# A change to a kernel

A Trainium2 kernel in raw Bass. Each change is traced through the code before it is run; then its result is given, and at the end why.

## The inputs

From the reference program:

~~~python
D_MODEL = 1024
BATCH = 1
SEQ = 256
DEPTH = 2
GRID_W = 64
CTX_LEN = 256
RWKV_HEADS = 8
RWKV_HEAD_DIM = 64
RWKV_WIDTH = RWKV_HEADS * RWKV_HEAD_DIM
DECAY_LORA = 64
AAA_LORA = 64
GATE_LORA = 128
N_DIR = 2
GN_EPS = 64e-5
MLA_HEADS = 8
QK_NOPE = 64
QK_ROPE = 32
QK_HEAD = QK_NOPE + QK_ROPE
V_HEAD = 64
MLA_WIDTH = MLA_HEADS * V_HEAD
Q_LORA = 384
KV_LORA = 128
ROPE_AXIS = QK_ROPE // 2
ROPE_THETA = 10000.0
Q_BLOCK = 128
FNO_GROUPS = 8
FNO_GROUP_DIM = 64
FNO_WIDTH = FNO_GROUPS * FNO_GROUP_DIM
N_BRANCH = 3
N_RWKV_IN = 3 * RWKV_WIDTH + N_DIR * DECAY_LORA + N_DIR * AAA_LORA + GATE_LORA
N_MLA_IN = Q_LORA + KV_LORA + QK_ROPE
N_IN = N_RWKV_IN + N_MLA_IN + FNO_WIDTH + N_BRANCH * D_MODEL
IN_SPLITS = (N_RWKV_IN, N_RWKV_IN + N_MLA_IN, N_RWKV_IN + N_MLA_IN + FNO_WIDTH)
FFN_HIDDEN = ((8 * D_MODEL + 3 * 256 - 1) // (3 * 256)) * 256
RMS_EPS = 1e-6
kernel_name = "hybrid_rwkv7_mla_fnet_dit_block"
~~~

The reference program's inputs, by name, type and shape:

~~~text
x: float32 [1, 256, 1024]
c: float32 [1, 1024]
ctx: float32 [1, 256, 1024]
c_ctx: float32 [1024]
w_mod: float32 [2, 1024, 6144]
b_mod: float32 [2, 6144]
g_norm1: float32 [2, 1024]
w_in: float32 [2, 1024, 6048]
mu_prev: float32 [2, 1920]
mu_next: float32 [2, 1920]
w0: float32 [2, 2, 512]
w2: float32 [2, 2, 64, 512]
a0: float32 [2, 2, 512]
a2: float32 [2, 2, 64, 512]
k_k: float32 [2, 512]
k_a: float32 [2, 512]
r_k: float32 [2, 8, 64]
g2: float32 [2, 128, 512]
gn_w: float32 [2, 512]
gn_b: float32 [2, 512]
w_rwkv_o: float32 [2, 512, 1024]
g_cq: float32 [2, 384]
g_ckv: float32 [2, 128]
w_uq: float32 [2, 384, 768]
w_ukv: float32 [2, 128, 1024]
g_qn: float32 [2, 96]
g_kn: float32 [2, 96]
w_mla_o: float32 [2, 512, 1024]
w_fno: float32 [2, 512, 1024]
w_out: float32 [2, 1024, 1024]
g_norm2: float32 [2, 1024]
w_ffn_in: float32 [2, 1024, 5632]
w_ffn_out: float32 [2, 2816, 1024]
~~~

## The kernel

This version passes the check below. Parts that the changes do not touch are left out, as marked.

~~~python
from contextlib import ExitStack
import concourse.bass as bass
import numpy as np
from concourse import mybir
FP32 = mybir.dt.float32
FP32R = mybir.dt.float32r
ACT = mybir.ActivationFunctionType
ALU = mybir.AluOpType
AX = mybir.AxisListType
P = 128
D = 1024
DT = D // P
SEQ = 256
CTX = 256
TOK = CTX + SEQ
DEPTH = 2
GRID_W = 64
HEADS = 8
HD = 64
PAIRS = HEADS // 2
WIDTH = HEADS * HD
NDIR = 2
Z_R, Z_K, Z_V, Z_W, Z_A, Z_G = 0, 4, 8, 12, 13, 14
Z_TILES = 15
N_RWKV_IN = Z_TILES * P
QK_NOPE, QK_ROPE = 64, 32
QK = QK_NOPE + QK_ROPE
VH = 64
# ... lines 29 to 39 left out
KAPPA = float(np.exp(-0.5))
CHUNK = 64
SEG_CHUNKS = SEQ // CHUNK
LEVELS = 6
# ... lines 44 to 49 left out
VEC_AT = {}
# ... lines 51 to 56 left out
def shape_constants():
# ... lines 58 to 79 left out
    for axis, pos in enumerate((t // GRID_W, t % GRID_W)):
# ... lines 81 to 91 left out
    masks = []
    for d in range(NDIR):
        earlier = (lambda a, b: a < b) if d == 0 else (lambda a, b: a > b)
        level = []
        for l in range(LEVELS):
# ... lines 97 to 103 left out
        masks.append(np.concatenate([stack(m) for m in parts], axis=1))
    out["masks"] = np.concatenate(masks, axis=1).astype(f)
    out["eye_heads"] = stack(np.eye(HD)).astype(f)
    return out
class Signal:
# ... lines 109 to 115 left out
    def mark(self, ins):
        self.made += Signal.trips
        return ins.then_inc(self.sem, 1)
# ... lines 119 to 128 left out
def build(nc, ins, out):
    Signal.every = []
    Signal.trips = 1
    with ExitStack() as ctx:
        ctx.enter_context(nc.allow_non_contiguous_dma(reason="two norm vectors as columns"))
        build_in(ctx, nc, ins, out)
def build_in(ctx, nc, ins, out):
    def sb(name, shape):
        return ctx.enter_context(nc.sbuf_tensor(name, shape, FP32))
    def sig(name):
        return Signal(ctx, nc, name)
    X = sb("X", [P, DT, TOK])
    ident = sb("ident", [P, P])
    ones = sb("ones", [P, P])
    head_ones = sb("head_ones", [P, P])
    eye_heads = sb("eye_heads", [P, HD])
    pick_heads = sb("pick_heads", [P, PAIRS, HEADS])
    spread_heads = sb("spread_heads", [HEADS, PAIRS, P])
    rope = sb("rope", [QK, 2 * SEQ + QK])
    pick = sb("pick", [QK, 4 * HEADS])
    masks = sb("masks", [P, NDIR, LEVELS + 3, HD])
    vec_rows = sb("vec_rows", [P, 2, P])
    vec = sb("vec", [P, N_VEC])
    bmod = sb("bmod", [P, N_BMOD])
    silu_c = sb("silu_c", [P, DT, 2])
    mod = sb("mod", [P, 6, DT, 2])
    scale_1 = sb("scale_1", [P, DT, 2])
    scale_2 = sb("scale_2", [P, DT, 2])
    mu_self = sb("mu_self", [P, Z_TILES])
    ka_rest = sb("ka_rest", [P, PAIRS])
    g_head = sb("g_head", [QK, 2])
# ... lines 160 to 167 stand in the diff
    def place(name, at, n, dtype=FP32):
        return nc.alloc_sbuf_tensor_at(name, [P, n], dtype, offset=arena + 4 * at)[:]
    def parts(name, at, tiles, n=TOK):
        return [place(f"{name}_{x}", at + i * tiles * n, tiles * n, FP32R).rearrange("p (k t) -> p k t", t=n)
                for i, x in enumerate(("high", "low"))]
    WORK0 = SLOTS * SLOT
    RING = place("RING", 0, SLOTS * SLOT).rearrange("p (s n) -> p s n", s=SLOTS)
    H0 = arena_n - 2 * DT * TOK
    W0 = H0 - 2 * CHUNKS * CHUNK_W
    WORK_N = arena_n - WORK0
    WORK = place("WORK", WORK0, WORK_N)
    HS = parts("H", H0, DT)
    WS2 = parts("W", W0, CHUNKS, CHUNK_W)
    def carve(mem, at, *shape):
        n = 1
        for s in shape:
            n *= s
        flat = mem[:, at:at + n]
        if len(shape) == 1:
            return flat
        names = "abcd"[:len(shape)]
        return flat.rearrange(f"p ({' '.join(names)}) -> p {' '.join(names)}",
                              **{k: s for k, s in zip(names[1:], shape[1:])})
    def v(name, i):
        at = VEC_AT[name][0] + i
        return vec[:, at:at + 1]
# ... lines 194 to 196 left out
    class Loads:
        def __init__(self, sources):
            self.sources = sources
            self.first = ring["next"]
            self.sent = 0
            ring["next"] += len(sources)
        def start(self, sp, n):
            for i in range(self.sent, n):
                sp.dma_start(self.view(i), self.sources[i]).then_inc(slot_full[(self.first + i) % SLOTS], 16)
# ... lines 206 to 218 left out
        def view(self, i):
            src = self.sources[i]
            k, w = src.shape[1], src.shape[2]
            s = (self.first + i) % SLOTS
            return RING[:, s, 0:k * w].rearrange("p (k w) -> p k w", k=k)
        def arrived(self, pe, i):
            n = self.first + i
            pe.wait_ge(slot_full[n % SLOTS], 16 * (n // SLOTS + 1))
            return self.view(i)
    class Chunks:
# ... lines 229 to 236 left out
        def issue(self, sp, ahead=None):
            last = {load: c for c, (load, *_) in enumerate(self.chunks)}
# ... lines 239 to 245 left out
        def make_high(self, act, c):
            self.loads.arrived(act, self.chunks[c][0])
            high_ready.mark(nc.scalar.activation(self.part(0, c), self.raw(c), ACT.Copy))
# ... lines 249 to 263 left out
        def high_ahead(self, act, before=None):
# ... lines 265 to 269 left out
        def low_ahead(self, dve, before=None):
# ... lines 271 to 307 left out
    def hold(eng, name="pe"):
        eng.sem_inc(waits_passed[name], 1)
# ... lines 310 to 364 left out
    def finish_modulation(dve, session):
        steps = 0
        for a, g in enumerate(session.supers):
            at = slice(16 * g, 16 * (g + 1))
# ... lines 369 to 371 left out
            if g != 1:
                which, dst, name = (1, scale_1, "g_norm1") if g == 0 else (4, scale_2, "g_norm2")
                at = VEC_AT[name][0]
# ... lines 375 to 379 left out
    def load_vectors(pool, l):
        pool.dma_start(vec_rows[0:N_BMOD, 0, :], ins["b_mod"][l].rearrange("(k p) -> k p", p=P)).then_inc(rows_in, 16)
        for name, k in VEC_ROWS:
            at = VEC_AT[name][0]
# ... lines 384 to 386 left out
            pool.dma_start(vec_rows[at:at + k, 1, :], src.rearrange("(k p) -> k p", p=P)).then_inc(rows_in, 16)
        pool.dma_start(w2_sb[:], ins["w2"][l].rearrange("d r c -> (d r) c")).then_inc(small_in, 16)
        pool.dma_start(a2_sb[:], ins["a2"][l].rearrange("d r c -> (d r) c")).then_inc(small_in, 16)
        pool.dma_start(g2_sb[:], ins["g2"][l]).then_inc(small_in, 16)
        pool.dma_start(g_head[:, 0:1], ins["g_qn"][l].rearrange("(a b) -> a b", b=1)).then_inc(small_in, 16)
        pool.dma_start(g_head[:, 1:2], ins["g_kn"][l].rearrange("(a b) -> a b", b=1)).then_inc(small_in, 16)
# ... lines 393 to 416 left out
    def opening(session, ahead):
        with stage() as block:
            @block.sync
            def _(sp):
                sp.dma_start(ident[:], ins["ident"]).then_inc(c_in, 16)
                sp.dma_start(c_rows[0:DT, :], ins["c_ctx"].rearrange("(k p) -> k p", p=P)).then_inc(c_in, 16)
                sp.dma_start(c_rows[DT:2 * DT, :], ins["c"][0].rearrange("(k p) -> k p", p=P)).then_inc(c_in, 16)
                for i in range(MOD_SLOTS):
                    session.load(sp, i)
                sp.dma_start(tokens[:, 0:2], ins["ctx"][0].rearrange("(t p) d -> p t d", p=P)).then_inc(x_in, 16)
                sp.dma_start(tokens[:, 2:4], ins["x"][0].rearrange("(t p) d -> p t d", p=P)).then_inc(x_in, 16)
# ... lines 428 to 430 left out
                for dst, name in CONSTS:
                    sp.dma_start(dst, ins[name]).then_inc(consts_in, 16)
# ... lines 433 to 476 left out
    def norm(scale, shift, t0, ahead, banks, save=False):
# ... lines 478 to 550 left out
    Z = carve(WORK, 0, Z_TILES, TOK)
# ... lines 552 to 598 left out
    INCL = [carve(WORK, F0 + (5 + d) * WIDTH * 4, PAIRS, TOK) for d in range(NDIR)]
# ... lines 600 to 604 left out
    def features(session):
# ... lines 606 to 612 left out
        with stage() as block:
# ... lines 614 to 630 left out
            def _(act):
# ... lines 632 to 653 left out
                for j in range(PAIRS):
                    for d in range(NDIR):
                        act.wait_ge(*gate_ready(NDIR * PAIRS + NDIR * j + d + 1))
                        h_ready.mark(nc.scalar.activation(KD[d][:, j], BB[d][:, j], ACT.Identity, scale=v("k_a", j), bias=ka_rest[:, j:j + 1]))
# ... lines 658 to 660 left out
            def _(pe):
                def gates(n):
# ... lines 663 to 668 left out
                    for d in range(NDIR):
                        product.mark(nc.tensor.matmul(BANK[:, (2 * n + d) % 4], w[of_dir(d), j * P:(j + 1) * P], Z[of_dir(d), z], start=True, stop=True))
                def weights(first, end):
                    for i in range(first, end):
# ... lines 673 to 682 left out
                for t in range(4):
                    last = nc.tensor.transpose(BANK[:, S_BANK, t * HEADS:(t + 1) * HEADS], head_rows[:, t * P:(t + 1) * P], ident[0:HEADS, 0:HEADS])
# ... lines 685 to 689 left out
                for t in range(4):
                    last = nc.tensor.transpose(BANK[0:HEADS, S_BANK, t * P:(t + 1) * P], by_token[:, t], ident[:])
# ... lines 692 to 708 left out
            def _(dve):
                def scan_gates(d, j):
                    dve.wait_ge(*gate_ready(NDIR * j + d + 1))
                    scaled.mark(nc.vector.tensor_tensor_scan(INCL[d][:, j], chunk_start, EXCL[d][:, j], 0.0, ALU.mult, ALU.add))
# ... lines 713 to 721 left out
                for j in range(PAIRS):
                    dve.wait_ge(*merged(j + 1))
                    dve_sig.mark(nc.vector.scalar_tensor_tensor(KK[:, j], Z[:, Z_K + j], v("k_k", j), BANK[:, j], ALU.mult, ALU.mult))
                for j in range(PAIRS):
                    dve.wait_ge(*dve_sig(j + 2))
                    for d in range(NDIR):
                        dve.wait_ge(*h_ready(NDIR * j + d + 1))
                        nc.vector.tensor_tensor(KD[d][:, j], KD[d][:, j], Z[:, Z_K + j], ALU.mult)
# ... lines 730 to 733 left out
    HALF = PAIRS * HD
    free = [(r_flat, 0, SLOTS * SLOT), (WORK, Z_W * TOK, Z_G * TOK), (WORK, WORK_USED, WORK_N)]
    def scratch(*shape):
        n = 1
        for s in shape:
            n *= s
        for i, (mem, at, end) in enumerate(free):
            if at + n <= end:
                free[i] = (mem, at + n, end)
                return carve(mem, at, *shape)
# ... lines 744 to 757 stand in the diff
    LM = [scratch(PAIRS, HD) for _ in range(NDIR)]
    X1 = [scratch(PAIRS, HD) for _ in range(NDIR)]
    WS = [scratch(PAIRS, HD) for _ in range(NDIR)]
    UP, DOWN = slice(0, HD), slice(HD, P)
    s_expo = sig("exponents_ready")
    s_exp = sig("exps_ready")
    s_exp_used = [sig(f"exps_used_{i}") for i in range(2)]
    s_qr = [sig(f"qr_ready_{d}") for d in range(NDIR)]
    s_ops = [sig(f"operands_ready_{d}") for d in range(NDIR)]
    s_qr2 = [sig(f"qr_kept_{d}") for d in range(NDIR)]
    s_gram = [sig(f"gram_{d}") for d in range(NDIR)]
    s_lts = [sig(f"lt_kept_{d}") for d in range(NDIR)]
    s_gram_out = [sig(f"gram_out_{d}") for d in range(NDIR)]
    s_bk_tok = [sig(f"bk_token_major_{d}") for d in range(NDIR)]
    s_v = [sig(f"values_kept_{d}") for d in range(NDIR)]
    s_v_tok = [sig(f"v_token_major_{d}") for d in range(NDIR)]
    s_bk_turned = [sig(f"bk_turned_{d}") for d in range(NDIR)]
    s_v_turned = [sig(f"v_turned_{d}") for d in range(NDIR)]
    s_lm = [sig(f"level_mask_{d}") for d in range(NDIR)]
    s_x1 = [sig(f"x1_product_{d}") for d in range(NDIR)]
    s_x1_out = [sig(f"x1_out_{d}") for d in range(NDIR)]
    s_tx = [sig(f"merge_product_{d}") for d in range(NDIR)]
# ... lines 780 to 800 stand in the diff
            for s in scan_signals:
                sp.sem_inc(s.sem, 1)
                s.made += 1
    Signal.end_stage()
    NL = LEVELS - 1
    N = SEG_CHUNKS
    def lanes(mask):
        return mask.unsqueeze(1).to_broadcast([P, PAIRS, HD])
    STEPS = 2 * N
    def chunk_of(d, i):
        return CHUNK * i if d == 0 else (CHUNK * (N - 1) + (TOK - CHUNK) * i) % TOK
    def scan(context_y):
        y0 = 0 if context_y else N
        def tokens(eng, d, i):
            t = chunk_of(d, i)
            return t if isinstance(i, int) else eng.snap(t, min_val=0, max_val=TOK - CHUNK)
        def run(eng, step):
            for first, end, need_y in ((0, N, context_y), (N, STEPS - 1, True)):
                Signal.trips = end - first
                with eng.Fori(first, end) as i:
                    step(i, need_y, True)
                Signal.trips = 1
            step(STEPS - 1, True, False)
        def level_mask(d, l):
            return masks[:, d, 1 + l]
        def at_step(s, i, k=1, n=0):
            return s.sem, s.base + k * i + n
        first_half = lambda d: slice(HD // 2 * d, HD // 2 * (d + 1))
        later_half = lambda d: first_half(1 - d)
# ... lines 830 to 837 stand in the diff
            def _(pool):
                def operands(i, t, d):
                    pool.wait_ge(*at_step(s_gram[d], i, 3))
                    pool.wait_ge(*at_step(s_bk_tok[d], i))
                    pool.wait_ge(*at_step(s_exp, i, 2, d + 1))
                    hold(pool, "pool")
# ... lines 844 to 855 stand in the diff
                                pool.wait_ge(*at_step(s_lts[d], i, 1, 1))
                            pool.wait_ge(*at_step(s_x1[d], i, NL, l - 1))
                            s_lm[d].mark(nc.gpsimd.tensor_tensor(LM[d], LTS[d], lanes(level_mask(d, l)), ALU.mult))
                        if more and l in (3, 5):
                            d = (l - 3) // 2
                            operands(i + 1, t[d], d)
                pool.wait_ge(*s_init(1))
                for d in range(NDIR):
                    operands(0, chunk_of(d, 0), d)
                y_clear.mark(nc.gpsimd.memset(Y, 0.0))
                run(pool, step)
            @block.scalar
            def _(act):
                def exps(i, t, d):
                    if d == 1:
                        act.wait_ge(*at_step(s_expo, i, 1, 1))
                    act.wait_ge(*at_step(s_ops[d], i))
                    act.wait_ge(*at_step(s_qr[d], i))
                    at = bass.ds(t, CHUNK)
                    e = EXPS[d]
                    excl = EXCL[0][:, :, at] if d == 0 else EXPO[:, 1]
# ... lines 877 to 902 stand in the diff
                            act.wait_ge(*at_step(s_x1[d], i, NL, l))
                            cols = slice(0, HD) if l < NL else first_half(d)
                            s_x1_out[d].mark(nc.scalar.activation(X1[d][:, :, cols], pairs(4 * d + B_L, 0)[:, :, cols], ACT.Copy))
                        if l == 1:
                            bk_token_major(1)
                        if more and l in (2, 4):
                            exps(i + 1, t[l // 2 - 1], l // 2 - 1)
                        if l in (1, 3):
# ... lines 911 to 929 stand in the diff
            @block.vector
            def _(dve):
                def exponents(i, t):
                    at = bass.ds(t, CHUNK)
                    whole = INCL[1][:, :, bass.ds(t + (CHUNK - 1), 1)].to_broadcast([P, PAIRS, CHUNK])
                    dve.wait_ge(*at_step(s_exp, i, 2))
                    hold(dve, "dve")
                    nc.vector.tensor_tensor(EXPO[:, 0], whole, EXCL[1][:, :, at], ALU.subtract)
                    s_expo.mark(nc.vector.tensor_tensor(EXPO[:, 1], whole, INCL[1][:, :, at], ALU.subtract))
                def operands(i, t, d):
                    at = bass.ds(t, CHUNK)
                    e = EXPS[d]
                    dve.wait_ge(*at_step(s_exp, i, 2, d + 1))
                    dve.wait_ge(*at_step(s_gram[d], i, 3))
                    dve.wait_ge(*at_step(s_bk_tok[d], i))
                    hold(dve, "dve")
                    nc.vector.tensor_tensor(BK[d][:, :, 0], BB[d][:, :, at], e[:, 2], ALU.mult)
                    nc.vector.tensor_tensor(QR[d][:, :, 0], KK[:, :, at], e[:, 0], ALU.mult)
                    s_qr[d].mark(nc.vector.tensor_tensor(QR[d][:, :, 1], Z[:, Z_R:Z_R + PAIRS, at], e[:, 1], ALU.mult))
# ... lines 949 to 969 stand in the diff
                        dve.wait_ge(*at_step(s_gram[d], i, 3, 2))
                        s_first[d].mark(nc.vector.tensor_tensor(T2[d], both, masks[:, d, 0:2].unsqueeze(2).to_broadcast([P, 2, PAIRS, HD]), ALU.mult))
                        dve.wait_ge(*at_step(s_first[d], i, 1, 1))
# ... lines 973 to 982 stand in the diff
                            dve.wait_ge(*at_step(s_t[d], i, LEVELS, l))
                            if l < LEVELS - 1:
                                s_t[d].mark(nc.vector.tensor_tensor(T2[d].rearrange("p q j t -> p (q j t)"), T2[d].rearrange("p q j t -> p (q j t)"),
                                                                    BANK[:, 4 * d + B_LT], ALU.subtract))
                            else:
                                for h in range(2):
                                    rows, cols = of_head(h, first_half(d)), later_half(d)
                                    last = nc.vector.tensor_tensor(T2[d][rows, 1, :, cols], T2[d][rows, 1, :, cols],
                                                                   pairs(4 * d + B_LT, HALF)[rows, :, cols], ALU.subtract)
                                s_t[d].mark(last)
# ... lines 993 to 997 left out
                            exponents(i + 1, t[1])
                        if more and l == 5:
                            operands(i + 1, t[1], 1)
                    if need_y:
                        dve.wait_ge(*y_clear(1))
                        for d in range(NDIR):
                            at = bass.ds(here[d], CHUNK)
                            dve.wait_ge(*at_step(s_y[d], i - y0, 1, 1))
                            dve.wait_ge(*at_step(s_y_out[1 - d], i - y0, 1, d))
# ... lines 1007 to 1020 stand in the diff
                run(dve, step)
            @block.tensor
            def _(pe):
                def each(bank, at, width, lhs, rhs, stride=None):
                    stride = stride or width
                    for j in range(PAIRS):
                        for rows in (UP, DOWN):
# ... lines 1028 to 1035 stand in the diff
                            k = of_head(h, k_rows)
                            last = nc.tensor.matmul(BANK[of_head(h, out_rows), bank, at + j * HD + out_cols.start:at + j * HD + out_cols.stop],
                                                    lhs[k, j, out_rows], rhs[k, j, out_cols], start=True, stop=True)
                    return last
                def step(i, need_y, more):
                    for d in range(NDIR):
                        bank = 4 * d
                        q = lambda j: QR[d][:, j, 0]
                        qr = lambda j: QR[d][:, j].rearrange("p q t -> p (q t)")
# ... lines 1045 to 1072 stand in the diff
                            hold(pe)
                            if l < NL:
                                s_x1[d].mark(each(4 * d + B_L, 0, HD, lambda j: LM[d][:, j], lambda j: T2[d][:, 0, j]))
                            else:
                                s_x1[d].mark(halves(4 * d + B_L, 0, later_half(d), first_half(d), LM[d], T2[d][:, 0], first_half(d)))
                        for d in range(NDIR):
                            pe.wait_ge(*at_step(s_x1_out[d], i, NL, l))
                            if l == 1:
                                pe.wait_ge(*at_step(s_arb[d], i, 1, 1))
                            hold(pe)
                            if l < NL:
                                each(4 * d + B_LT, 0, HD, lambda j: T2[d][:, 1, j], lambda j: X1[d][:, j])
                                s_tx[d].mark(each(4 * d + B_LT, HALF, HD, lambda j: X1[d][:, j], lambda j: T2[d][:, 1, j]))
                            else:
                                s_tx[d].mark(halves(4 * d + B_LT, HALF, first_half(d), later_half(d), X1[d], T2[d][:, 1], later_half(d)))
                    for d in range(NDIR):
                        pe.wait_ge(*at_step(s_gram_out[d], i, 1, 1))
                        pe.wait_ge(*at_step(s_qr2[d], i, 1, 1))
# ... lines 1091 to 1127 stand in the diff
    TILES = PAIRS * TOK
    OR0 = WORK0 + F0 + 3 * TILES + TOK * 2
    O_R = parts("o_rwkv", OR0, PAIRS)
    def rwkv_output(l, t0, ahead):
        n = TOK - t0
        A1 = carve(WORK, F0 + 6 * WIDTH * 4, PAIRS, TOK)
        A2 = carve(WORK, F0 + 7 * WIDTH * 4, PAIRS, TOK)
        head_rows = carve(WORK, F0 + 5 * WIDTH * 4 + 2 * TOK, TOK)[0:HEADS]
        A3 = carve(WORK, F0 + 8 * WIDTH * 4, PAIRS, TOK)
        A4 = carve(WORK, WORK_USED, PAIRS, TOK)
        with stage() as block:
# ... lines 1139 to 1145 left out
            def _(pe):
# ... lines 1147 to 1157 left out
                for j in range(PAIRS):
                    pe.wait_ge(*evacuated(j + 1))
                    product.mark(nc.tensor.matmul(BANK[:, 4 + j, 0:n], g2_sb[:, j * P:(j + 1) * P], Z[:, Z_G, t0:], start=True, stop=True))
# ... lines 1161 to 1164 left out
            def _(act):
# ... lines 1166 to 1170 left out
                for j in range(PAIRS):
                    act.wait_ge(*gate_ready(j + 1))
                    high_ready.mark(nc.scalar.activation(O_R[0][:, j, t0:], A4[:, j, t0:], ACT.Copy))
            @block.vector
            def _(dve):
                c = 0
                for j in range(PAIRS):
                    dve_sig.mark(nc.vector.tensor_tensor(A1[:, j, t0:], KD[0][:, j, t0:], KD[1][:, j, t0:], ALU.add))
# ... lines 1179 to 1181 left out
                    scaled.mark(nc.vector.tensor_tensor(A1[:, j, t0:], A1[:, j, t0:], Z[:, Z_R + j, t0:], ALU.mult))
                    dve.wait_ge(*sums(j + 1))
                    dve_sig.mark(nc.vector.scalar_tensor_tensor(Y[:, j, t0:], BANK[:, j, 0:n], -1.0 / HD, Y[:, j, t0:], ALU.mult, ALU.add))
                c = 3 * PAIRS
                for j in range(PAIRS):
                    dve.wait_ge(*product(j + 1))
                    evacuated.mark(nc.vector.tensor_tensor(A3[:, j, t0:], BANK[:, 4 + j, 0:n], Z[:, Z_V + j, t0:], ALU.mult))
                dve.wait_ge(*sums(PAIRS + 1))
                c += 1
                dve_sig.mark(nc.vector.tensor_scalar(head_rows[:, 0:n], BANK[0:HEADS, 0, 0:n], 1.0 / HD, GN_EPS, ALU.mult, ALU.add))
                dve.wait_ge(*dve_sig(c))
                merged.mark(nc.vector.reciprocal(head_rows[:, 0:n], head_rows[:, 0:n]))
                for j in range(PAIRS):
# ... lines 1195 to 1199 left out
                    dve_sig.mark(nc.vector.scalar_tensor_tensor(Y[:, j, t0:], Y[:, j, t0:], v("gn_b", j), A3[:, j, t0:], ALU.add, ALU.add))
# ... lines 1201 to 1216 left out
    MT = carve(WORK, M1, 4, TOK)
# ... lines 1218 to 1227 left out
    def mla_project(l, w, ahead):
        groups = (((3,), KV_LORA, "g_ckv"), ((2, 0, 1), Q_LORA, "g_cq"))
        sq = carve(WORK, 5 * TOK, 6, TOK)
        with stage() as block:
# ... lines 1232 to 1235 left out
            def _(pe):
                def sum_group(g, first):
                    tiles = groups[g][0]
                    for i, m in enumerate(tiles):
                        pe.wait_ge(*squares(first + i + 1))
                        last = nc.tensor.matmul(BANK[:, 5 + g], ones[:], sq[:, m], start=(i == 0), stop=(i == len(tiles) - 1))
                    sums.mark(last)
                for c, m in enumerate(MLA_ORDER):
                    wm = w.arrived(pe, c)
                    rows = P if m < 4 else QK_ROPE
# ... lines 1246 to 1253 left out
            def _(act):
# ... lines 1255 to 1259 left out
                for c, m in enumerate(MLA_ORDER):
                    rows = P if m < 4 else QK_ROPE
# ... lines 1262 to 1270 left out
            def _(dve):
                def scale(g):
# ... lines 1273 to 1289 left out
    Q_SCALE = carve(WORK, M1 + 4 * TOK + 256, 2, HEADS, 4)
    def mla_heads(l, tq, loads):
# ... lines 1292 to 1298 left out
        turned = lambda h: MT[0:QK, 3, h % 2 * SEQ:(h % 2 + 1) * SEQ]
# ... lines 1300 to 1304 left out
        with stage() as block:
# ... lines 1306 to 1373 left out
            def _(act):
# ... lines 1375 to 1378 left out
                for u in range(U):
                    h = u % HEADS
                    t = tq if is_q(u) else 0
                    rows = slice(0, QK if is_q(u) else QK_NOPE)
# ... lines 1383 to 1444 left out
    def attention(tq, ahead):
# ... lines 1446 to 1452 left out
        with stage() as block:
# ... lines 1454 to 1457 left out
            def _(pe):
                for u in range(-2, U + 2):
# ... lines 1460 to 1465 left out
                    if u >= 2:
                        h, q = units[u - 2]
                        rows = slice((h % 2) * VH, (h % 2 + 1) * VH)
# ... lines 1469 to 1484 left out
            def _(dve):
                c = 0
                for u in range(-1, U + 2):
# ... lines 1488 to 1500 left out
                    if u >= 2:
                        h, q = units[u - 2]
                        rows = slice((h % 2) * VH, (h % 2 + 1) * VH)
# ... lines 1504 to 1509 left out
            def _(act):
                for u in range(U + 1):
                    if u < U:
# ... lines 1513 to 1516 left out
                        squares.mark(nc.scalar.activation(PR(u)[:, 0:keys(u)], BANK[:, SCORES[u % 4], 0:keys(u)], ACT.Exp, bias=stat[:, 1, u:u + 1],
                                                          scale=Q_SCALE[:, 0, h, q:q + 1], accum_out=stat[:, 2, 2 * u:2 * u + 1]))
# ... lines 1519 to 1535 left out
    def fourier(l, t0, w, ahead):
        n = TOK - t0
        tiles = list(range(t0 // P, 4))
        with stage() as block:
            @block.sync
            def _(sp):
                sp.dma_start(dft_feature, ins["dft_feature"]).then_inc(dft_in, 16)
                sp.dma_start(dft_token, ins["dft_token"].rearrange("(t p) n -> p t n", p=P)).then_inc(dft_in, 16)
# ... lines 1544 to 1798 left out
    HALF_CHUNKS = FT // 2
    def ffn_out_weights(l):
# ... lines 1801 to 1806 left out
        def used(c):
            x, at = divmod(c, HALF_CHUNKS)
            return product(4 * (x + 1)) if at == HALF_CHUNKS - 1 else slot_used(c + 1 - x)
        return Chunks(sources, chunks, used)
    def ffn_out(l, t0, w, session, ahead):
# ... lines 1812 to 1818 left out
        with stage() as block:
# ... lines 1820 to 1843 left out
            def _(pe):
                for c in range(2 * HALF_CHUNKS):
                    x, at = divmod(c, HALF_CHUNKS)
# ... lines 1847 to 1960 left out
~~~

## The check

Each version is built for the chip and then run in the instruction-level simulator with its race detector on. The run must end, and the outputs must be finite and agree with the reference within bounds. A version can fail by a data race, a semaphore race, a deadlock, NaN or inf, wrong values, a read of memory that it has not written, or a refusal by the build. The simulator fills memory that was never written with NaN and refuses most reads of bytes that still belong to an earlier tile.

## Change 1, to the kernel above

~~~diff
--- before.py
+++ after.py
@@ -160,8 +160,7 @@
     w2_sb = sb("w2_sb", [P, WIDTH])
     a2_sb = sb("a2_sb", [P, WIDTH])
     g2_sb = sb("g2_sb", [P, WIDTH])
-    DEC = [sb(f"decay_{d}", [HD, HEADS]) for d in range(NDIR)]
-    DEC_KEPT = [sb(f"decay_kept_{d}", [HD, HEADS]) for d in range(NDIR)]
+    DEC = [sb(f"decay_{d}", [P, PAIRS]) for d in range(NDIR)]
     BANK = ctx.enter_context(nc.psum_tensor("BANK", [P, 8, 512], FP32))
     arena = (nc.sbuf_base + 63) // 64 * 64
     arena_n = (nc.sbuf_usable_end - arena) // 64 * 16
@@ -744,14 +743,15 @@
         raise ValueError(f"no room for {shape}: {[(a, e) for _, a, e in free]}")
     QR = [scratch(PAIRS, 2, HD) for _ in range(NDIR)]
     BK = [scratch(PAIRS, 2, HD) for _ in range(NDIR)]
-    VF = [scratch(PAIRS, 2, HD) for _ in range(NDIR)]
+    VF = [scratch(PAIRS, HD) for _ in range(NDIR)]
     T2 = [scratch(2, PAIRS, HD) for _ in range(NDIR)]
-    QRG = [scratch(HEADS, 2, HD) for _ in range(NDIR)]
-    STATE_V = [scratch(HEADS, HD) for _ in range(NDIR)]
-    SA_V = [scratch(HEADS, HD) for _ in range(NDIR)]
-    BK_TOK = [scratch(HEADS, HD) for _ in range(NDIR)]
-    ARB = [scratch(HEADS, HD) for _ in range(NDIR)]
-    SD = [scratch(HEADS, HD) for _ in range(NDIR)]
+    QR_KEPT = [scratch(PAIRS, 2, HD) for _ in range(NDIR)]
+    GRAM_X = [scratch(PAIRS, 2, HD) for _ in range(NDIR)]
+    STATE = [scratch(PAIRS, HD) for _ in range(NDIR)]
+    V_X = [scratch(PAIRS, HD) for _ in range(NDIR)]
+    SA = [scratch(PAIRS, HD) for _ in range(NDIR)]
+    BK_TOK = [scratch(2, PAIRS, HD) for _ in range(NDIR)]
+    ARB = [scratch(PAIRS, HD) for _ in range(NDIR)]
     EXPO = scratch(2, PAIRS, HD)
     EXPS = [scratch(3, PAIRS, HD) for _ in range(NDIR)]
     LTS = [scratch(PAIRS, HD) for _ in range(NDIR)]
@@ -780,21 +780,22 @@
     s_t = [sig(f"inverse_merged_{d}") for d in range(NDIR)]
     s_w = [sig(f"w_product_{d}") for d in range(NDIR)]
     s_w_out = [sig(f"w_out_{d}") for d in range(NDIR)]
-    s_sa_v = [sig(f"values_doubled_{d}") for d in range(NDIR)]
     s_sa = [sig(f"sa_product_{d}") for d in range(NDIR)]
     s_sa_out = [sig(f"sa_out_{d}") for d in range(NDIR)]
     s_y = [sig(f"y_product_{d}") for d in range(NDIR)]
-    s_add = [sig(f"state_product_decayed_{d}") for d in range(NDIR)]
+    s_add = [sig(f"state_product_added_{d}") for d in range(NDIR)]
     s_ds = [sig(f"state_product_{d}") for d in range(NDIR)]
     s_y_out = [sig(f"y_added_{d}") for d in range(NDIR)]
-    s_sd = [sig(f"state_decayed_{d}") for d in range(NDIR)]
+    s_turned_1, s_w_1, s_y_1, s_y_2 = sig("bk_turned_first"), sig("w_first"), sig("y_first"), sig("y_second")
+    s_ds_1 = [sig(f"state_product_first_{d}") for d in range(NDIR)]
+    s_dec = [sig(f"decay_ready_{d}") for d in range(NDIR)]
     s_st = [sig(f"state_new_{d}") for d in range(NDIR)]
     s_init = sig("state_cleared")
     y_clear = sig("y_cleared")
     s_first = [sig(f"first_level_{d}") for d in range(NDIR)]
     s_arb = [sig(f"arb_kept_{d}") for d in range(NDIR)]
-    scan_signals = [s_expo, s_exp, s_init, *s_qr, *s_ops, *s_qr2, *s_gram, *s_lts, *s_gram_out, *s_bk_tok, *s_bk_turned, *s_v_turned, *s_add, *s_v, *s_v_tok, *s_sa_v, *s_lm, *s_x1, *s_x1_out,
-                    *s_tx, *s_t, *s_w, *s_w_out, *s_sa, *s_sa_out, *s_y, *s_ds, *s_y_out, *s_sd, *s_st, *s_first, *s_arb]
+    scan_signals = [s_expo, s_exp, s_init, *s_qr, *s_ops, *s_qr2, *s_gram, *s_lts, *s_gram_out, *s_bk_tok, *s_bk_turned, *s_v_turned, *s_add, *s_v, *s_v_tok, *s_lm, *s_x1, *s_x1_out,
+                    *s_tx, *s_t, *s_w, *s_w_out, *s_sa, *s_sa_out, *s_y, *s_ds, *s_y_out, *s_dec, s_turned_1, s_w_1, s_y_1, s_y_2, *s_ds_1, *s_st, *s_first, *s_arb]
     with stage() as block:
         @block.sync
         def _(sp):
@@ -830,8 +831,6 @@
         def of_head(h, half):
             return slice(h * HD + half.start, h * HD + half.stop)
         B_L, B_LT, B_G, B_S = 0, 1, 2, 3
-        by_head = lambda tile, h: (tile.rearrange("p (j h) t -> p j h t", h=2)[:, :, h] if len(tile.shape) == 3 else
-                                   tile.rearrange("p (j h) q t -> p j h q t", h=2)[:, :, h])
         pairs = lambda bank, a: BANK[:, bank, a:a + HALF].rearrange("p (j t) -> p j t", j=PAIRS)
         with stage() as block:
             @block.gpsimd
@@ -844,12 +843,6 @@
                     s_ops[d].mark(nc.gpsimd.tensor_tensor(BK[d][:, :, 1], KD[d][:, :, bass.ds(t, CHUNK)], EXPS[d][:, 2], ALU.mult))
                 def step(i, need_y, more):
                     t = [tokens(pool, d, i + 1) for d in range(NDIR)] if more else None
-                    for d in range(NDIR):
-                        pool.wait_ge(*at_step(s_st[d], i))
-                        pool.wait_ge(*at_step(s_exp, i, 2, d + 1))
-                        hold(pool, "pool")
-                        nc.gpsimd.tensor_copy(DEC_KEPT[d][:], DEC[d][:])
-                        s_sd[d].mark(nc.gpsimd.tensor_tensor(SD[d][UP], STATE_V[d][UP], DEC[d][:].unsqueeze(2).to_broadcast([HD, HEADS, HD]), ALU.mult))
                     for l in range(1, LEVELS):
                         for d in range(NDIR):
                             if l == 1:
@@ -877,26 +870,20 @@
                     incl = INCL[0][:, :, at] if d == 0 else EXPO[:, 0]
                     nc.scalar.activation(e[:, 0], excl, ACT.Exp, scale=-KAPPA)
                     nc.scalar.activation(e[:, 1], incl, ACT.Exp, scale=-KAPPA)
-                    nc.scalar.activation(e[:, 2], incl, ACT.Exp, scale=KAPPA)
-                    act.wait_ge(*at_step(s_sd[d], i))
-                    for h, rows in enumerate((UP, DOWN)):
-                        last = nc.scalar.activation(DEC[d][:].rearrange("p (j h) -> p j h", h=2)[:, :, h:h + 1],
-                                                    INCL[d][rows, :, bass.ds(t + (CHUNK - 1), 1)], ACT.Exp, scale=-KAPPA)
-                    s_exp.mark(last)
+                    s_exp.mark(nc.scalar.activation(e[:, 2], incl, ACT.Exp, scale=KAPPA))
                 def step(i, need_y, more):
                     here = [tokens(act, d, i) for d in range(NDIR)]
                     t = [tokens(act, d, i + 1) for d in range(NDIR)] if more else None
                     def bk_token_major(d):
                         act.wait_ge(*at_step(s_bk_turned[d], i, 1, 1))
                         act.wait_ge(*at_step(s_ds[d], i))
-                        s_bk_tok[d].mark(nc.scalar.activation(BK_TOK[d].rearrange("p g t -> p (g t)"), BANK[:, 4 * d + B_S], ACT.Copy))
+                        s_bk_tok[d].mark(nc.scalar.activation(BK_TOK[d].rearrange("p q j t -> p (q j t)"), BANK[:, 4 * d + B_S], ACT.Copy))
                     for d in range(NDIR):
-                        act.wait_ge(*at_step(s_gram[d], i, 3, 1))
+                        act.wait_ge(*at_step(s_gram[d], i, 3, 2))
                         act.wait_ge(*at_step(s_lm[d], i, NL))
                         s_lts[d].mark(nc.scalar.activation(LTS[d], BANK[:, 4 * d + B_LT].rearrange("p (j q t) -> p j q t", j=PAIRS, q=2)[:, :, 0], ACT.Copy))
                         act.wait_ge(*at_step(s_v_tok[d], i))
-                        v_here = Z[:, Z_V:Z_V + PAIRS, bass.ds(here[d], CHUNK)]
-                        s_v[d].mark(nc.scalar.activation(VF[d], v_here.unsqueeze(2).to_broadcast([P, PAIRS, 2, HD]), ACT.Copy))
+                        s_v[d].mark(nc.scalar.activation(VF[d], Z[:, Z_V:Z_V + PAIRS, bass.ds(here[d], CHUNK)], ACT.Copy))
                     bk_token_major(0)
                     for l in range(1, LEVELS):
                         for d in range(NDIR):
@@ -911,19 +898,17 @@
                             d = (l - 1) // 2
                             act.wait_ge(*at_step(s_v_turned[d], i, 1, 1))
                             act.wait_ge(*at_step(s_ds[d], i))
-                            s_v_tok[d].mark(nc.scalar.activation(STATE_V[d][DOWN].rearrange("p g t -> p (g t)"), BANK[DOWN, 4 * d + B_S], ACT.Copy))
+                            s_v_tok[d].mark(nc.scalar.activation(V_X[d], pairs(4 * d + B_S, 0), ACT.Copy))
                         if l >= 4:
                             d = l - 4
-                            act.wait_ge(*at_step(s_v_tok[d], i, 1, 1))
-                            s_sa_v[d].mark(nc.scalar.activation(SA_V[d][DOWN].rearrange("p g t -> p (g t)"), BANK[DOWN, 4 * d + B_S], ACT.Copy))
+                            act.wait_ge(*at_step(s_st[d], i))
+                            s_dec[d].mark(nc.scalar.activation(DEC[d][:].unsqueeze(2), INCL[d][:, :, bass.ds(here[d] + (CHUNK - 1), 1)], ACT.Exp, scale=-KAPPA))
                     for d in range(NDIR):
                         act.wait_ge(*at_step(s_w[d], i, 1, 1))
                         s_w_out[d].mark(nc.scalar.activation(WS[d], pairs(4 * d + B_L, 0), ACT.Copy))
                     for d in range(NDIR):
                         act.wait_ge(*at_step(s_sa[d], i, 1, 1))
-                        for h, rows in enumerate((UP, DOWN)):
-                            last = nc.scalar.activation(by_head(SA_V[d][UP], h), pairs(4 * d + B_LT, 0)[rows], ACT.Copy, scale=-1.0)
-                        s_sa_out[d].mark(last)
+                        s_sa_out[d].mark(nc.scalar.activation(SA[d], pairs(4 * d + B_LT, 0), ACT.Copy, scale=-1.0))
                 for d in range(NDIR):
                     exps(0, chunk_of(d, 0), d)
                 run(act, step)
@@ -949,21 +934,17 @@
                 def keep(i, d):
                     dve.wait_ge(*at_step(s_ds[d], i))
                     dve.wait_ge(*at_step(s_qr[d], i, 1, 1))
-                    for h, rows in enumerate((UP, DOWN)):
-                        last = nc.vector.tensor_copy(by_head(QRG[d][UP], h), QR[d][rows])
-                    s_qr2[d].mark(last)
+                    s_qr2[d].mark(nc.vector.tensor_copy(QR_KEPT[d], QR[d]))
                 def step(i, need_y, more):
                     here = [tokens(dve, d, i) for d in range(NDIR)] if need_y else None
                     t = [tokens(dve, d, i + 1) for d in range(NDIR)] if more else None
                     def gram_out(d):
                         dve.wait_ge(*at_step(s_gram[d], i, 3, 3))
-                        for h, rows in enumerate((UP, DOWN)):
-                            last = nc.vector.tensor_tensor(
-                                by_head(QRG[d][DOWN], h).rearrange("p j q t -> p j (q t)"),
-                                BANK[rows, 4 * d + B_G].rearrange("p (j n) -> p j n", j=PAIRS),
-                                masks[rows, d, LEVELS + 1:LEVELS + 3].rearrange("p q t -> p (q t)").unsqueeze(1).to_broadcast([HD, PAIRS, 2 * HD]),
-                                ALU.mult)
-                        s_gram_out[d].mark(last)
+                        s_gram_out[d].mark(nc.vector.tensor_tensor(
+                            GRAM_X[d].rearrange("p j q t -> p j (q t)"),
+                            BANK[:, 4 * d + B_G].rearrange("p (j n) -> p j n", j=PAIRS),
+                            masks[:, d, LEVELS + 1:LEVELS + 3].rearrange("p q t -> p (q t)").unsqueeze(1).to_broadcast([P, PAIRS, 2 * HD]),
+                            ALU.mult))
                     for d in range(NDIR):
                         both = BANK[:, 4 * d + B_L:4 * d + B_LT + 1].rearrange("p b (j n) -> p b j n", j=PAIRS)[:, :, :, 0:HD]
                         dve.wait_ge(*at_step(s_lts[d], i, 1, 1))
@@ -973,10 +954,7 @@
                         s_t[d].mark(nc.vector.tensor_tensor(T2[d].rearrange("p q j t -> p (q j) t"), T2[d].rearrange("p q j t -> p (q j) t"),
                                                             eye_heads[:].unsqueeze(1).to_broadcast([P, 2 * PAIRS, HD]), ALU.add))
                         lt = BANK[:, 4 * d + B_LT].rearrange("p (j q t) -> p j q t", j=PAIRS, q=2)
-                        for h, rows in enumerate((UP, DOWN)):
-                            last = nc.vector.tensor_tensor(by_head(ARB[d][UP], h), lt[rows, :, 1],
-                                                           masks[rows, d, LEVELS + 2].unsqueeze(1).to_broadcast([HD, PAIRS, HD]), ALU.mult)
-                        s_arb[d].mark(last)
+                        s_arb[d].mark(nc.vector.tensor_tensor(ARB[d], lt[:, :, 1], lanes(masks[:, d, LEVELS + 2]), ALU.mult))
                     for l in range(1, LEVELS):
                         for d in range(NDIR):
                             dve.wait_ge(*at_step(s_tx[d], i, NL, l))
@@ -1007,14 +985,13 @@
                             hold(dve, "dve")
                             s_y_out[d].mark(nc.vector.tensor_tensor(Y[:, :, at], Y[:, :, at], pairs(4 * d + B_G, 0), ALU.add))
                     for d in range(NDIR):
-                        dve.wait_ge(*at_step(s_sd[d], i, 1, 1))
                         dve.wait_ge(*at_step(s_ds[d], i, 1, 1))
-                        s_add[d].mark(nc.vector.tensor_tensor(STATE_V[d][UP], BANK[UP, 4 * d + B_S].rearrange("p (g t) -> p g t", g=HEADS),
-                                                              DEC_KEPT[d][:].unsqueeze(2).to_broadcast([HD, HEADS, HD]), ALU.mult))
+                        s_add[d].mark(nc.vector.tensor_tensor(STATE[d], STATE[d], pairs(4 * d + B_S, 0), ALU.add))
                         dve.wait_ge(*at_step(s_add[d], i, 1, 1))
-                        s_st[d].mark(nc.vector.tensor_tensor(STATE_V[d][UP], STATE_V[d][UP], SD[d][UP], ALU.add))
-                nc.vector.memset(STATE_V[0][UP], 0.0)
-                s_init.mark(nc.vector.memset(STATE_V[1][UP], 0.0))
+                        dve.wait_ge(*at_step(s_dec[d], i, 1, 1))
+                        s_st[d].mark(nc.vector.tensor_tensor(STATE[d], STATE[d], DEC[d][:].unsqueeze(2).to_broadcast([P, PAIRS, HD]), ALU.mult))
+                nc.vector.memset(STATE[0], 0.0)
+                s_init.mark(nc.vector.memset(STATE[1], 0.0))
                 exponents(0, chunk_of(1, 0))
                 for d in range(NDIR):
                     operands(0, chunk_of(d, 0), d)
@@ -1028,8 +1005,16 @@
                             last = nc.tensor.matmul(BANK[rows, bank, at + j * stride:at + j * stride + width],
                                                     lhs(j)[rows], rhs(j)[rows], start=True, stop=True)
                     return last
-                def heads():
-                    return [(2 * j + h, j, rows) for j in range(PAIRS) for h, rows in enumerate((UP, DOWN))]
+                OWN, OTHER = (UP, DOWN), (DOWN, UP)
+                eye = lambda j: eye_heads[:]
+                def side_by_side(width, *products):
+                    last = [None] * len(products)
+                    for j in range(PAIRS):
+                        for x, (bank, at, rows, lhs, rhs, start, stop) in enumerate(products):
+                            for h in range(2):
+                                last[x] = nc.tensor.matmul(BANK[OWN[h], bank, at + j * width:at + (j + 1) * width], lhs(j)[rows[h]], rhs(j)[rows[h]],
+                                                           start=start and (j == 0 or stop), stop=stop and (j == PAIRS - 1 or start))
+                    return last
                 def halves(bank, at, out_rows, out_cols, lhs, rhs, k_rows):
                     for j in range(PAIRS):
                         for h in range(2):
@@ -1045,28 +1030,37 @@
                         pe.wait_ge(*at_step(s_qr[d], i, 1, 1))
                         pe.wait_ge(*at_step(s_sa_out[d], i))
                         hold(pe)
-                        s_gram[d].mark(each(bank + B_LT, 0, 2 * HD, lambda j: BK[d][:, j, 0], qr))
                         s_gram[d].mark(each(bank + B_L, 0, HD, q, lambda j: BK[d][:, j, 0], 2 * HD))
                         pe.wait_ge(*at_step(s_ops[d], i, 1, 1))
                         if need_y:
                             pe.wait_ge(*at_step(s_y_out[d], i - y0))
                         hold(pe)
-                        s_gram[d].mark(each(bank + B_G, 0, 2 * HD, lambda j: BK[d][:, j, 1], qr))
-                    for d in range(NDIR):
-                        pe.wait_ge(*at_step(s_add[d], i))
-                        hold(pe)
-                        for j in range(PAIRS):
-                            last = nc.tensor.transpose(BANK[:, 4 * d + B_S, j * P:(j + 1) * P], BK[d][:, j].rearrange("p q t -> p (q t)"), ident[:])
-                        s_bk_turned[d].mark(last)
+                        for ins in side_by_side(2 * HD, (bank + B_LT, 0, OWN, lambda j: BK[d][:, j, 0], qr, True, True),
+                                                (bank + B_G, 0, OTHER, lambda j: BK[d][:, j, 1], qr, True, True)):
+                            s_gram[d].mark(ins)
+                        if d == 0:
+                            pe.wait_ge(*at_step(s_add[0], i))
+                            pe.wait_ge(*at_step(s_add[1], i))
+                            pe.wait_ge(*at_step(s_ops[1], i, 1, 1))
+                            pe.wait_ge(*at_step(s_qr[1], i, 1, 1))
+                            hold(pe)
+                        turned = side_by_side(HD, (B_S + 4 * d, 0, OWN, lambda j: BK[d][:, j, 0], eye, True, True),
+                                              (B_S + 4 * (1 - d), HALF, OTHER, lambda j: BK[1 - d][:, j, 1], eye, True, True))
+                        if d == 0:
+                            s_turned_1.mark(turned[1])
+                            pe.wait_ge(*at_step(s_turned_1, i, 1, 1))
+                            hold(pe)
+                        else:
+                            s_bk_turned[1].mark(turned[0])
+                            s_bk_turned[0].mark(turned[1])
                     for l in range(1, LEVELS):
                         if l in (1, 3):
                             d = (l - 1) // 2
                             pe.wait_ge(*at_step(s_bk_tok[d], i, 1, 1))
                             pe.wait_ge(*at_step(s_v[d], i, 1, 1))
                             hold(pe)
-                            for j in range(PAIRS):
-                                last = nc.tensor.transpose(BANK[:, 4 * d + B_S, j * P:(j + 1) * P], VF[d][:, j].rearrange("p q t -> p (q t)"), ident[:])
-                            s_v_turned[d].mark(last)
+                            turned = side_by_side(HD, (4 * d + B_S, 0, OTHER, lambda j: VF[d][:, j], eye, True, True))
+                            s_v_turned[d].mark(turned[0])
                         for d in range(NDIR):
                             pe.wait_ge(*at_step(s_t[d], i, LEVELS, l))
                             pe.wait_ge(*at_step(s_lm[d], i, NL, l))
@@ -1091,37 +1085,41 @@
                         pe.wait_ge(*at_step(s_v_tok[d], i, 1, 1))
                         pe.wait_ge(*at_step(s_st[d], i))
                         hold(pe)
-                        for g, j, rows in heads():
-                            last = nc.tensor.matmul(BANK[rows, 4 * d + B_L, j * HD:(j + 1) * HD], QRG[d][:, g, 0], STATE_V[d][:, g],
-                                                    start=True, stop=True)
-                        s_w[d].mark(last)
+                    w_own = lambda d, first: (4 * d + B_L, 0, OWN, lambda j: QR_KEPT[d][:, j, 0], lambda j: STATE[d][:, j], first, not first)
+                    w_other = lambda d, first: (4 * d + B_L, 0, OTHER, lambda j: GRAM_X[d][:, j, 0], lambda j: V_X[d][:, j], first, not first)
+                    y_own = lambda d, first: (4 * d + B_G, 0, OWN, lambda j: STATE[d][:, j], lambda j: QR_KEPT[d][:, j, 1], first, False)
+                    y_other = lambda d, first: (4 * d + B_G, 0, OTHER, lambda j: V_X[d][:, j], lambda j: GRAM_X[d][:, j, 1], first, False)
+                    s_w_1.mark(side_by_side(HD, w_own(0, True), w_other(1, True))[1])
                     if need_y:
-                        for d in range(NDIR):
-                            for g, j, rows in heads():
-                                nc.tensor.matmul(BANK[rows, 4 * d + B_G, j * HD:(j + 1) * HD], STATE_V[d][:, g], QRG[d][:, g, 1],
-                                                 start=(j == 0), stop=False)
+                        s_y_1.mark(side_by_side(HD, y_own(0, True), y_other(1, True))[1])
+                    pe.wait_ge(*at_step(s_w_1, i, 1, 1))
+                    hold(pe)
+                    one, zero = side_by_side(HD, w_own(1, False), w_other(0, False))
+                    s_w[1].mark(one)
+                    s_w[0].mark(zero)
+                    if need_y:
+                        pe.wait_ge(*at_step(s_y_1, i - y0, 1, 1))
+                        hold(pe)
+                        s_y_2.mark(side_by_side(HD, y_own(1, False), y_other(0, False))[1])
                     for d in range(NDIR):
                         pe.wait_ge(*at_step(s_w_out[d], i, 1, 1))
                         pe.wait_ge(*at_step(s_t[d], i, LEVELS, LEVELS))
                         hold(pe)
-                        s_sa[d].mark(each(4 * d + B_LT, 0, HD, lambda j: T2[d][:, 1, j], lambda j: WS[d][:, j]))
+                        solved, added = side_by_side(HD, (4 * d + B_LT, 0, OWN, lambda j: T2[d][:, 1, j], lambda j: WS[d][:, j], True, True),
+                                                     (4 * d + B_S, 0, OTHER, lambda j: BK_TOK[d][:, 1, j], lambda j: V_X[d][:, j], True, False))
+                        s_sa[d].mark(solved)
+                        s_ds_1[d].mark(added)
                     if need_y:
+                        pe.wait_ge(*at_step(s_y_2, i - y0, 1, 1))
                         for d in range(NDIR):
                             pe.wait_ge(*at_step(s_sa_out[d], i, 1, 1))
                             hold(pe)
-                            for g, j, rows in heads():
-                                last = nc.tensor.matmul(BANK[rows, 4 * d + B_G, j * HD:(j + 1) * HD], SA_V[d][UP, g], ARB[d][UP, g],
-                                                        start=False, stop=(j == PAIRS - 1))
-                            s_y[d].mark(last)
+                            s_y[d].mark(side_by_side(HD, (4 * d + B_G, 0, OWN, lambda j: SA[d][:, j], lambda j: ARB[d][:, j], False, True))[0])
                     for d in range(NDIR):
                         pe.wait_ge(*at_step(s_sa_out[d], i, 1, 1))
-                        pe.wait_ge(*at_step(s_bk_tok[d], i, 1, 1))
-                        pe.wait_ge(*at_step(s_sa_v[d], i, 1, 1))
+                        pe.wait_ge(*at_step(s_ds_1[d], i, 1, 1))
                         hold(pe)
-                        for g, j, rows in heads():
-                            last = nc.tensor.matmul(BANK[UP, 4 * d + B_S, g * HD:(g + 1) * HD], BK_TOK[d][:, g], SA_V[d][:, g],
-                                                    start=True, stop=True)
-                        s_ds[d].mark(last)
+                        s_ds[d].mark(side_by_side(HD, (4 * d + B_S, 0, OWN, lambda j: BK_TOK[d][:, 0, j], lambda j: SA[d][:, j], False, True))[0])
                 pe.wait_ge(*s_init(1))
                 run(pe, step)
         Signal.end_stage()
~~~

### Trace

1. Hunks in order.
- Buffers: `DEC` becomes `[P, PAIRS]`; `DEC_KEPT` goes.
- Scratch: `VF`, `ARB` shrink; `QRG`, `STATE_V`, `SA_V`, `SD` give way to `QR_KEPT`, `GRAM_X`, `STATE`, `V_X`, `SA`; `BK_TOK` becomes `(2, PAIRS, HD)`.
- Signals: `s_sa_v`, `s_sd` go; `s_turned_1`, `s_w_1`, `s_y_1`, `s_y_2`, `s_ds_1`, `s_dec` come, all listed in `scan_signals`.
- `by_head` goes.
- Pool: the state-decay block goes.
- Scalar: `DEC` moves to `l >= 4`; the `LTS` wait goes from gram count 1 to 2; copies become full-height.
- Vector: `keep`, `gram_out`, `ARB`, the state update and the memsets become full-height.
- Tensor: `side_by_side` with `OWN`/`OTHER`; gram order, turning, W, Y, SA and state products rewritten in banks 0 to 7.

2. Space. Per direction the columns were VF 512, QRG 1024, STATE_V 512, SA_V 512, BK_TOK 512, ARB 512, SD 512. They are now 256, 1024 (two of 512), 512 (two of 256), 256, 512, 256, 0. Usage falls, and `DEC` shrinks too. Signals rise by a net four. This closes.

3. Does the crossing stay consistent? `OTHER` with h=0 writes UP from operand rows DOWN, so a head's result lands in the opposite half. G = `(bank + B_G, 0, OTHER, BK[..1], qr)` leaves head 0 in DOWN; `GRAM_X` copies straight, so it is crossed. `VF` turned by `OTHER` makes `V_X` crossed, and `BK[1-d][:, j, 1]` by `OTHER` makes `BK_TOK[:, 1]` crossed. `w_other`, `y_other` and the `added` product each use two crossed operands with `OTHER`, which brings them home. `STATE`, `QR_KEPT`, `SA`, `ARB`, `WS` and `BK_TOK[:, 0]` stay own and use `OWN`. Masks and `eye_heads` are stacked twice, so a crossed half sees the same mask. It closes.

4. Shapes of the products (out = lhs.T @ rhs). W: `QR_KEPT` [key, tok] with `STATE` [key, val] gives [tok, val]; `GRAM_X` [ktok, qtok] with `V_X` [ktok, val] gives the same. Y: `STATE`.T with QR gives [val, tok]; `V_X`.T with `GRAM_X`, and `SA`.T with `ARB`, match. State: `BK_TOK`.T with `SA` or `V_X` gives [key, val]. Turning by `eye` gives [tok, ch]. Widths are 64, with 128 for gram; j=3 ends at column 512. All agree.

5. Start and stop. `start and (j == 0 or stop)`: (True, True) starts every matmul. (True, False) starts only at j=0, once per half h. The Trainium skill's PSUM page says a `first_mm` clears the bits of the whole bank in the quadrants written, so j=1..3 overwrite and the later (False, …) pass adds. For W in bank 0: `w_own(0, True)` starts, `w_other(0, False)` adds. Bank 4: `w_other(1, True)`, then `w_own(1, False)`. Y: start, add, then SA·ARB with (False, True). Bank 3: `added` (True, False), then `BK_TOK[0]`·`SA` (False, True). In turning, the second (True, True) family clears bits but not the data of the other columns, and nothing accumulates there. Closed.

6. Can row tiles collide in one bank and quadrant? The skill's PSUM page says two unordered TensorE writes from different row tiles of one tiling mode into one bank × quadrant raise a collision. Within a `side_by_side` call the two families sit in different banks. Across calls:
- Bank 3 OWN at d=0, then OTHER at d=1; bank 7 the reverse. Between them stands `pe.wait_ge(*at_step(s_turned_1, i, 1, 1))`, marked on `turned[1]`, the last matmul issued; the TensorE page says matmuls complete in program order.
- W is separated by `s_w_1`; Y first to second by `s_y_1`; second to SA·ARB by `s_y_2`, each marked on the last family.
- Bank 3 `added` OTHER, then OWN: `s_ds_1[d]` is waited.
- Bank 2 G by OTHER, then `y_own(0)`: `s_gram_out` is waited.
- B_S from the previous step's OWN into bank 7 OTHER: both `s_add[0]` and `s_add[1]` are waited.
- V turning is OTHER after `s_bk_tok`; `added` is OTHER after `s_v_tok`.
None is left open.

7. Gram counts. The order is now L, LT, G, giving 3i+1, +2, +3. Scalar reads LT at +2, vector reads L and LT at +2 after `s_lts`, `gram_out` at +3. LT is complete at +2, and G is another bank. `LTS` at +1 would have been early; the diff raised it to 2.

8. PSUM reads against rewrites. `BK_TOK[0]` reads bank 3 after `s_bk_turned[0]`, marked on `turned[1]` at d=1 (bank 3 OTHER); bank 7 waits for `turned[0]` (OWN), its OTHER part being older. `V_X` reads B_S before `added`, since PE waits `s_v_tok[d]` for both directions before W. The vector add reads B_S after `s_ds`; the next turning waits `s_add`. G is rewritten after `s_y_out`, or after `s_gram_out` where no y is needed. Closed.

9. SBUF hazards.
- `V_X` rewrite waits `s_ds[d]` at i, after all its readers of step i−1 in PE order. `VF` waits `s_v_tok`.
- `QR_KEPT` waits `s_ds` and `s_qr`.
- `GRAM_X` and `ARB` wait for a gram count PE reaches only after last step's products.
- `BK[1][:, :, 1]` is read at d=0: its pool rewrite waits `s_bk_tok[1]`, which follows. Its write is awaited by `s_ops[1]` before the d=0 turning.
- `STATE` add waits `s_ds` i+1, after both readers; the multiply waits `s_add` and `s_dec`. The add at step i follows step i−1's multiply through PE's `s_st` wait and `s_ds`.
- `DEC` rewrite waits `s_st[d]` at i, the last multiply.
All bytes are written full height before reading; `STATE` is memset over 128 partitions and PE waits `s_init(1)`.

10. Is the decay right? Before: `dS*DEC_KEPT + STATE*DEC`. Now: `(STATE + dS)*DEC`, equal. `DEC` uses `here[d] + (CHUNK - 1)`, chunk i's column, maximum 448+63 = 511, within TOK. For i=0 it is made inside step 0 at l=4 and l=5, before the vector engine uses it.

11. Deadlock? PE at d=0 of step i newly waits `s_ops[1]` and `s_qr[1]` at i+1. Those come from `operands(i, …, 1)` at l=5 of step i−1, or from the prologue; they need `s_gram[1]` at 3i, `s_bk_tok[1]` at i and `s_exp`, none from gram 0 of step i. `bk_token_major(0)` comes after gram 1; scalar already waits gram 1 for `LTS` before it, so no cycle. `s_dec` at step i needs `s_st` of step i−1, which needs `s_dec` of step i−1, already issued. Pool's removed wait on `s_st` was a consumer only; its marks `s_sd` have no printed waiter left.

12. Counts. `s_y_1` and `s_y_2` are marked only under `need_y` and waited at `i - y0`; with `context_y` false that is N marks, i−y0 from 0 to 3. The other new signals mark once per step. `Signal.end_stage` is left out; the printed use of `hold` is only an increment. The loop name `ins` in PE `step` shadows an unused outer name there.

13. Legality. PE writes 64 rows starting at 0 or 64 from operands starting at 64 or 0, tile positions the skill allows, and `halves` also crosses. GpSimd touches no PSUM. Vector operands now all start at partition 0 in these ops.

14. Forecast: the riskiest access is the OTHER turning into bank 7 while older work sits there, closed by the waits on `s_add[1]` and `s_turned_1`. No printed line leaves a fault; the remainder is risk in unseen lines. The version should pass.

Verdict before the run: it passes the check (chance of passing: 83 in 100).

### Result

The version passed the check. It also gave the right result on a Trainium2 chip.

## Why change 1 passed

A near version failed with a data race:

~~~text
PsumBankConflict: PSUM bank conflict (core 0): Activation READ(BANK) and the earlier PE WRITE(BANK) both use PSUM bank 1, partitions 0-31, and nothing orders them: the earlier instruction is PE instruction #564 and engine Activation is only synchronized with PE instructions through #551.
Prior Instruction I-2598 :  PE Matmult out=[dt.float32@BANK_set+896:[[4096, 64], [1, 128]]] in=[dt.float32@RING_49_set+384:[[6144, 64], [1, 128]], dt.float32@RING_49_set+1408:[[6144, 64], [1, 64]]] start_tensor_calc=True stop_tensor_calc=True tile_size=(64, 64) tile_position=(0, 0) 
[cut]
~~~

From that version to this one:

~~~diff
--- before.py
+++ after.py
@@ -880,5 +880,5 @@
                         s_bk_tok[d].mark(nc.scalar.activation(BK_TOK[d].rearrange("p q j t -> p (q j t)"), BANK[:, 4 * d + B_S], ACT.Copy))
                     for d in range(NDIR):
-                        act.wait_ge(*at_step(s_gram[d], i, 3, 1))
+                        act.wait_ge(*at_step(s_gram[d], i, 3, 2))
                         act.wait_ge(*at_step(s_lm[d], i, NL))
                         s_lts[d].mark(nc.scalar.activation(LTS[d], BANK[:, 4 * d + B_LT].rearrange("p (j q t) -> p j q t", j=PAIRS, q=2)[:, :, 0], ACT.Copy))
~~~

The place where the near version breaks is the order of the gram products. In the kernel before the change, `B_LT` was issued first, so count 1 of `s_gram[d]` meant that LT was done. Now `B_L` comes first and LT shares a `side_by_side` call with `B_G`, so the counts mean L, LT, G. The scalar read into `LTS` takes bank `4 * d + B_LT` and must wait for `at_step(s_gram[d], i, 3, 2)`.

The near version differs only in that wait, which stood at 1. Its message names PE instruction #564, writing `BANK_set+896` with 128 columns: 896 = 512 + 3·128, which is bank 1, j=3, the upper half. PE was known only through #551. By the code, L's last matmul is followed by j, product and half in turn, so LT at j=3, h=0 is the 13th matmul after it, and 564 − 551 = 13. The message as printed names the reader only as an Activation read of bank 1; the one line that differs stands before the `LTS` copy, which for d=0 reads that bank.

The rule is in the message and in the Trainium skill's PSUM page: two engines on one bank and quadrant must be ordered. With 2, the mark sits on LT's last matmul, and matmuls complete in program order by the TensorE page. The row-tile switches are held by waits such as `s_turned_1`; no run of a version without those is shown.

The trace in hindsight. The forecast was right. Step 7 decided the place that the near version broke: it gives the order L, LT, G, counts 3i+1, +2, +3, and says that "`LTS` at +1 would have been early". The message confirms this. The last step named the turning into bank 7 as riskiest; no run shown tests that. Step 12 left `Signal.end_stage` unseen; the pass shows that it did no harm here, and the chip run gave the right result.

To carry over. When products that mark one counting semaphore are reordered or interleaved, recount for every waiter which product each count now stands for, and check that a reader of a PSUM bank waits for the last matmul into that bank.
